# A change to a kernel

A Trainium2 kernel in Tile. Each change is traced through the code before it is run; then its result is given, and at the end why.

## The inputs

From the reference program:

~~~python
D_MODEL = 1024
BATCH = 1
SEQ = 1024
DEPTH = 2
HEAD_DIM = 64
NSA_HEADS = 8
NSA_KV_HEADS = 2
CMP_LEN = 32
CMP_STRIDE = 16
SEL_LEN = 64
SEL_TOPK = 16
NSA_WINDOW = 512
SWA_HEADS = 8
SWA_KV_HEADS = 2
SWA_WINDOW = 128
Q_BLOCK = 128
MLSTM_HEADS = 4
MLSTM_QK_DIM = 128
MLSTM_V_DIM = 256
MLSTM_CHUNK = 64
CONV_WIDTH = 4
FFN_HIDDEN = -(-8 * D_MODEL // (3 * 256)) * 256
RMS_EPS = 1e-6
NEG_INF = -1e30
FORCE_SCORE = 1e9
NSA_REP = NSA_HEADS // NSA_KV_HEADS
SWA_REP = SWA_HEADS // SWA_KV_HEADS
AB_SPLITS = (NSA_HEADS * HEAD_DIM,) + (NSA_KV_HEADS * HEAD_DIM,) * 6 + (NSA_HEADS * 3, SWA_HEADS * HEAD_DIM, SWA_KV_HEADS * HEAD_DIM, SWA_KV_HEADS * HEAD_DIM)
AB_IN = sum(AB_SPLITS)
AB_MIX = (NSA_HEADS + SWA_HEADS) * HEAD_DIM
C_SPLITS = (2 * MLSTM_HEADS * MLSTM_QK_DIM, MLSTM_HEADS * MLSTM_V_DIM, MLSTM_HEADS * MLSTM_V_DIM, MLSTM_HEADS, MLSTM_HEADS)
C_IN = sum(C_SPLITS)
C_MIX = MLSTM_HEADS * MLSTM_V_DIM
kernel_name = 'nsa_swasink_mlstm_hybrid'
~~~

The reference program's inputs, by name, type and shape:

~~~text
x: float32 [1, 1024, 1024]
norm_mix: float32 [2, 1024]
norm_ffn: float32 [2, 1024]
ffn_w_gate: float32 [2, 1024, 2816]
ffn_w_up: float32 [2, 1024, 2816]
ffn_w_down: float32 [2, 2816, 1024]
ab_w_in: float32 [1, 1024, 2072]
ab_gate_bias: float32 [1, 24]
nsa_pos_k: float32 [1, 32, 64]
nsa_pos_v: float32 [1, 32, 64]
nsa_cmp_k_w1: float32 [1, 2048, 64]
nsa_cmp_k_w2: float32 [1, 64, 64]
nsa_cmp_v_w1: float32 [1, 2048, 64]
nsa_cmp_v_w2: float32 [1, 64, 64]
swa_sinks: float32 [1, 8]
ab_w_out: float32 [1, 1024, 1024]
c_w_in: float32 [1, 1024, 3080]
c_conv_w: float32 [1, 4, 1024]
c_conv_b: float32 [1, 1024]
c_igate_bias: float32 [1, 4]
c_fgate_bias: float32 [1, 4]
c_w_out: float32 [1, 1024, 1024]
final_norm: float32 [1024]
~~~

## The kernel

This version passes the check below. Parts that the changes do not touch are left out, as marked.

~~~python
import numpy as np
import concourse.bass as bass
# ... lines 3 to 8 stand in the diff
OP = mybir.AluOpType
AX = mybir.AxisListType
PSUM = bass.MemoryType.PSUM
D, T, P, H5 = 1024, 1024, 128, 512
NC = D // P
# ... lines 14 to 20 stand in the diff
        self.tc, self.nc, self.a, self.out = tc, tc.nc, a, out
    def page(self, tag, name, dt=F32, w=H5):
        n = PAGES[tag]
# ... lines 24 to 32 stand in the diff
        self.wp = ctx.enter_context(tc.tile_pool(name="wp", bufs=2))
        self.pg = ctx.enter_context(tc.tile_pool(name="pg", bufs=1))
        self.sm = ctx.enter_context(tc.tile_pool(name="sm", bufs=4))
        self.ps = ctx.enter_context(tc.tile_pool(name="ps", bufs=4, space=PSUM))
        self.dr = ctx.enter_context(tc.tile_pool(name="dr", bufs=1, space=bass.MemoryType.DRAM))
    def consts(self):
        nc, a = self.nc, self.a
        self.ident = self.cst.tile([P, P], F32, name="ident")
# ... lines 41 to 50 left out
        at = 0
# ... lines 52 to 66 left out
    def v(self, name, i):
        c = self.col[name] + i
        return self.vec[:, c:c + 1]
    def hi_copy(self, out, in_, eng="pool"):
        nc = self.nc
        if eng == "pool":
            nc.gpsimd.tensor_scalar(out, in_, 1.0, 0.0, op0=OP.mult, op1=OP.add)
        elif eng == "act":
            nc.scalar.copy(out, in_)
        else:
            nc.vector.tensor_copy(out, in_)
    def lo_sub(self, out, in_, hi):
        self.nc.vector.tensor_tensor(out, in_, hi.bitcast(F32), op=OP.subtract)
    def load_w(self, src, kc, width=256):
        nc = self.nc
        st = self.wp.tile([P, 8, 256], F32, name="ws", tag="ws")
        nc.sync.dma_start(st[:, :kc, :width], src.rearrange("(k p) n -> p k n", p=P))
        return [st[:, :kc, i:min(i + P, width)] for i in range(0, width, P)]
    def split_w(self, st):
        nc = self.nc
        kc, n = st.shape[1], st.shape[2]
        w = self.wp.tile([P, 2, 8, P], F32R, name="whl", tag="whl")
        self.w_i = getattr(self, "w_i", 0) + 1
        self.hi_copy(w[:, 0, :kc, :n], st, "act" if self.w_i % 2 else "pool")
        self.lo_sub(w[:, 1, :kc, :n], st, w[:, 0, :kc, :n])
        return w
    def product(self, ps, w, xs, start=True, stop=True):
        nc = self.nc
        n = len(xs)
        for k, (xh, xl) in enumerate(xs):
            nc.tensor.matmul(ps, w[:, 0, k], xh, start=(start and k == 0), stop=False)
            nc.tensor.matmul(ps, w[:, 0, k], xl, start=False, stop=False)
            nc.tensor.matmul(ps, w[:, 1, k], xh, start=False, stop=(stop and k == n - 1))
    def norm_begin(self):
        self.xs = [[None] * NC for _ in range(2)]
        self.sq = [None, None]
# ... lines 103 to 109 left out
        self.xs[hf][c] = (xh, xl)
        self.square(h, hf)
    def square(self, h, hf):
        nc = self.nc
        if self.sq[hf] is None:
            self.sq[hf] = self.cst.tile([P, H5], F32, name="sqa", tag=f"rb{hf}", bufs=1)
# ... lines 116 to 123 left out
        for hf in range(2):
# ... lines 125 to 136 left out
    def times_r(self, out, ps, hf, scale=1.0):
        nc = self.nc
        if scale == 1.0:
            nc.vector.tensor_tensor(out, ps, self.rb[hf], op=OP.mult)
        else:
            nc.vector.scalar_tensor_tensor(out, ps, scale, self.rb[hf], op0=OP.mult, op1=OP.mult)
    def begin(self):
        nc, a = self.nc, self.a
# ... lines 145 to 162 stand in the diff
                self.norm_chunk(h, hf, c, "nm", 0)
        self.norm_end()
    def attn_consts(self):
        nc, a = self.nc, self.a
        self.mk = self.at.tile([P, 5, P], F32R, name="mk")
        mk = self.mk.bitcast(F32)
# ... lines 169 to 179 stand in the diff
            nc.gpsimd.affine_select(self.mk8, self.mk8, [[-1, 4]], OP.not_equal, 1.0, base=-4 * k,
                                    channel_multiplier=1)
        self.pat = self.at.tile([P, 3], F32, name="pat")
        nc.vector.memset(self.pat, 1.0)
        nc.gpsimd.affine_select(self.pat, self.pat, [[-8, 3]], OP.is_ge, 0.0, base=-64, channel_multiplier=1)
        nc.gpsimd.affine_select(self.pat, self.pat, [[8, 3]], OP.is_ge, 0.0, base=71, channel_multiplier=-1)
        self.sink = self.at.tile([P, 8], F32, name="sink")
        s = a["swa_sinks"]
        nc.sync.dma_start(self.sink, bass.AP(tensor=s.tensor, offset=s.offset, ap=[[0, P], [1, 8]]))
        self.gbias = self.at.tile([24, 1], F32, name="gbias")
        nc.sync.dma_start(self.gbias, self.flat(a["ab_gate_bias"]).rearrange("(p o) -> p o", o=1))
        self.lg = self.at.tile([P, 8, 24], F32, name="lg")
# ... lines 192 to 199 stand in the diff
            self.lo_sub(kb[0:64], kf[s], ka[s])
            i = br + 1 if br < 2 else 0
            nc.scalar.copy(kb[64:88], self.pat[64:88, i:i + 1].to_broadcast([24, H5]))
            self.K[br, g, hf] = (ka, kb)
    def build_v(self, vf, br, hf):
        nc = self.nc
        p = self.tmp_ps()
        for j in range(4):
# ... lines 208 to 214 stand in the diff
            self.V[br, g, hf] = vt
    def ab_in(self):
# ... lines 217 to 223 stand in the diff
            def f(ps, hf):
                q = self.page("w", "qf")
                self.times_r(q, ps, hf, 0.125)
                qh = self.page("w", "qh", F32R)
                ql = self.page("w", "ql", F32R)
# ... lines 229 to 235 stand in the diff
                kf = self.page("w", "kf")
                self.times_r(kf, ps, hf)
                self.build_k(kf, br, hf)
            return f
        def v_tile(br):
            def f(ps, hf):
                vf = self.page("w", "vf")
                self.times_r(vf, ps, hf)
                self.build_v(vf, br, hf)
            return f
        def c_tile(kv):
            def f(ps, hf):
                for g in range(2):
                    if hf == 0:
                        self.kvs[kv, g] = self.page("k", "kvs")
                    s = slice(64 * g, 64 * g + 64)
                    for q in range(2):
                        nc.vector.tensor_tensor(self.kvs[kv, g][64 * q:64 * q + 64, hf * 256:(hf + 1) * 256],
                                                ps[s, q::2], self.rb[hf][s, q::2], op=OP.mult)
                if hf:
                    self.compress(kv)
            return f
        def g_tile(ps, hf):
            z = self.page("w", "gz")[0:24]
            self.nc.vector.tensor_tensor(z, ps[0:24], self.rb[hf][0:24], op=OP.mult)
            nc.vector.tensor_scalar(z, z, self.gbias, None, op0=OP.add)
            self.log_sigmoid(z, z)
            p = self.tmp_ps()
# ... lines 264 to 276 stand in the diff
                nc.sync.dma_start(st[:, :, :width], w_in[:, c0:c0 + width].rearrange("(k p) n -> p k n", p=P))
                ws = [st[:, :, :P]]
            else:
                ws = self.load_w(w_in[:, c0:c0 + width], NC)
            for w, f in zip(ws, fs):
                w = self.split_w(w)
                for hf in range(2):
# ... lines 284 to 289 stand in the diff
        t = self.page("w", "lst")[0:n]
        nc.vector.scalar_tensor_tensor(t, z, -1.0, z, op0=OP.mult, op1=OP.min)
        nc.scalar.activation(t, t, AF.Exp)
        nc.scalar.activation(t, t, AF.Ln, bias=1.0)
        nc.vector.scalar_tensor_tensor(out, z, 0.0, t, op0=OP.min, op1=OP.subtract)
    def compress(self, kv):
        nc, a = self.nc, self.a
        nb = 63
        w1 = self.wp.tile([P, 16, 64], F32, name="cw1", tag="ws")
# ... lines 299 to 305 stand in the diff
        post = self.at.tile([P, 16], F32, name="post", tag=f"post{kv}")
        nc.vector.tensor_copy(post, pp[:, :16])
        ps = self.tmp_ps()
        for i in range(16):
            nc.tensor.matmul(ps[:64, 128:129], w1[:, i], post[:, i:i + 1], start=(i == 0), stop=(i == 15))
        bias = self.at.tile([64, 1], F32, name="cbias", tag=f"cbias{kv}")
        nc.vector.tensor_copy(bias, ps[:64, 128:129])
        for g in range(2):
# ... lines 314 to 319 left out
            po = self.tmp_ps()
            if kv == 0:
                nc.tensor.matmul(po[:64, :nb], w2, s, start=True, stop=True)
                ka = self.at.tile([P, P], F32R, name=f"kac{g}")
                kb = self.at.tile([P, P], F32R, name=f"kbc{g}")
# ... lines 325 to 331 left out
            else:
                nc.tensor.matmul(po[:nb, :64], s, w2, start=True, stop=True)
                vt = self.at.tile([P, P], F32R, name=f"vtc{g}")
                nc.vector.memset(vt.bitcast(F32), 0.0)
                nc.scalar.copy(vt[:nb, 0:64], po[:nb, :64])
                nc.vector.tensor_tensor(vt[:nb, 64:128], po[:nb, :64], vt[:nb, 0:64].bitcast(F32), op=OP.subtract)
                self.Vc[g] = vt
# ... lines 339 to 345 stand in the diff
                nc.tensor.matmul(p[:, at:at + n], qa[:, r * P:(r + 1) * P], ka, start=True, stop=False,
                                 skip_group_check=True)
                nc.tensor.matmul(p[:, at:at + n], qb[0:88, r * P:(r + 1) * P], kb[0:88], start=False, stop=True,
                                 skip_group_check=True)
                at += n
            s = p[:, :at]
# ... lines 352 to 354 left out
            else:
                sv = s.rearrange("p (a b) -> p a b", a=mask.shape[1]) if len(mask.shape) == 3 else s
# ... lines 357 to 359 left out
    def key_parts(self, br, g, lo, hi):
        out = []
        while lo <= hi:
            hf = lo // 4
            e = min(hi, hf * 4 + 3)
            ka, kb = self.K[br, g, hf]
            s = slice((lo % 4) * P, (e % 4 + 1) * P)
# ... lines 367 to 388 stand in the diff
            for br in range(2):
                c = slice(4 + 4 * br, 8 + 4 * br)
                first = 0 if br == 0 else max(0, n - 4)
                if two:
                    w = (4 - first) * P
                    self.scores_stats(qa, qb, self.key_parts(br, g, first, 3), w,
                                      None if br == 0 else mk[:, 0:w], nm[:, 0, c], ls[:, 0, c])
                    w = (n - 3) * P
                    self.scores_stats(qa, qb, self.key_parts(br, g, 4, n), w,
                                      mk[:, 640 - w:640], nm[:, 1, c], ls[:, 1, c])
                else:
# ... lines 400 to 405 stand in the diff
                m = sm[:, 0]
                nc.vector.tensor_tensor(m, nm[:, 0], nm[:, 1], op=OP.min)
                d = sm[:, 2:4]
                nc.vector.tensor_tensor(d, m[:, None, :].to_broadcast([P, 2, 12]), nm, op=OP.subtract)
                nc.scalar.activation(d, d, AF.Exp)
                nc.vector.tensor_mul(d, d, ls)
# ... lines 412 to 421 left out
            nc.vector.tensor_tensor(cc.rearrange("p (b r) -> p b r", b=3), lc.rearrange("p (b r) -> p b r", b=3),
                                    gate, op=OP.add)
        else:
            nb = 4
            st = self.sm.tile([P, 2, 4], F32, name="stb")
            nm, ls = st[:, 0], st[:, 1]
            first = max(0, n - 1)
# ... lines 429 to 434 stand in the diff
            nc.vector.scalar_tensor_tensor(m, sink, -1.0, nm, op0=OP.mult, op1=OP.min)
            d = sm[:, 1:3]
            nc.vector.tensor_sub(d[:, 0], m, nm)
            nc.vector.tensor_add(d[:, 1], m, sink)
            nc.scalar.activation(d, d, AF.Exp)
# ... lines 440 to 449 left out
        nc.vector.tensor_tensor(cv[:, :, 1], ccv, cv[:, :, 0].bitcast(F32), op=OP.subtract)
        p = self.tmp_ps("cps")
        nc.tensor.transpose(p[:rows, :P], ct[:, :rows].bitcast(F32), self.ident)
# ... lines 453 to 461 stand in the diff
                    edge = br == 1 and j == n - 4
                    m = self.mk[:, 4] if j == n else self.mk[:, 0] if edge else None
                    ka, kb = self.K[br, g, j // 4]
                    s = slice((j % 4) * P, (j % 4 + 1) * P)
                    todo.append((ka[:, s], kb[:, s], self.V[br, g, j // 4][:, s], m))
        else:
            for j in range(max(0, n - 1), n + 1):
                ka, kb = self.K[2, g, j // 4]
# ... lines 470 to 472 left out
        po = self.acc("po")
        idb = self.identr[:, None, :].to_broadcast([P, 4, P])
        for i, (ka, kb, vt, m) in enumerate(todo):
            sp = self.tmp_ps("st")
            nc.tensor.matmul(sp, ka, qa, start=True, stop=False)
# ... lines 478 to 523 stand in the diff
            ws = self.load_w(w_out[:, c2 * 256:(c2 + 1) * 256], NC)
            for i, w in enumerate(ws):
                c = c2 * 2 + i
                w = self.split_w(w)
                for hf in range(2):
                    h = self.page("h", "h")
                    nc.sync.dma_start(h, self.spill[c][:, hf * H5:(hf + 1) * H5])
                    ps = self.acc()
                    self.product(ps, w, xs[hf])
                    nc.vector.tensor_add(h, h, ps)
                    self.h[hf][c] = h
                    self.norm_chunk(h, hf, c, "nf", layer)
        self.norm_end()
    def ffn(self, layer, last):
# ... lines 538 to 543 stand in the diff
            for m in range(c0, c1, 2):
                wgs = self.load_w(wg[:, m * P:(m + 2) * P], NC)
                wus = self.load_w(wu[:, m * P:(m + 2) * P], NC)
                for i in range(2):
                    wgi, wui = self.split_w(wgs[i]), self.split_w(wus[i])
                    for hf in range(2):
# ... lines 550 to 561 left out
                        self.hi_copy(hh, u, "pool")
                        self.lo_sub(hl, u, hh)
                        hid[m + i, hf] = (hh, hl)
# ... lines 565 to 592 stand in the diff
        st = self.wp.tile([P, 8, 256], F32, name="ws", tag="ws")
        nc.vector.memset(st[:, :, :P], 0.0)
        for j in range(2):
            nc.sync.dma_start(st[:, :, 32 * j:32 * j + 4],
                              w_in[:, 3072 + 4 * j:3076 + 4 * j].rearrange("(k p) n -> p k n", p=P))
        w = self.split_w(st[:, :, :P])
        bias = self.ml.tile([4, 2], F32, name="gb")
        nc.sync.dma_start(bias[:, 0:1], self.flat(a["c_igate_bias"]).rearrange("(p o) -> p o", o=1))
        nc.sync.dma_start(bias[:, 1:2], self.flat(a["c_fgate_bias"]).rearrange("(p o) -> p o", o=1))
# ... lines 602 to 608 stand in the diff
        for hf in range(2):
            nc.vector.memset(rt[hf], 0.0)
            ps = self.acc()
            self.product(ps, w, self.xs[hf])
# ... lines 613 to 618 left out
            M = self.M[hf]
# ... lines 620 to 642 left out
        self.tcol = self.ml.tile([P, 8, 4, 4], F32, name="tcol")
        for hf in range(2):
            p = self.tmp_ps()
            for j in range(4):
                nc.tensor.transpose(p[:, j * P:(j + 1) * P], rt[hf][:, j * P:(j + 1) * P], self.ident)
            for j in range(4):
                nc.vector.tensor_copy(self.tcol[:, hf * 4 + j],
                                      p[:, j * P:(j + 1) * P].rearrange("p (k h) -> p k h", k=4)[:, :, 0:4])
# ... lines 651 to 657 stand in the diff
        for h in range(4):
            nc.tensor.matmul(p[:, h * 8:h * 8 + 8], sel[:, h], dec, start=True, stop=True)
        self.dec = self.ml.tile([P, 4, 8], F32, name="decb")
        nc.vector.tensor_copy(self.dec.rearrange("p a b -> p (a b)"), p[:, :32])
        self.sel = sel
    def c_body(self):
# ... lines 664 to 675 stand in the diff
                raw = self.page("w", "raw", w=515)
# ... lines 677 to 683 left out
                nc.vector.tensor_scalar(y, raw[:, 0:512], self.v("cw", m), None, op0=OP.mult)
                for j in range(1, 4):
                    nc.vector.scalar_tensor_tensor(y, raw[:, j:j + 512], self.v("cw", j * 8 + m), y,
                                                   op0=OP.mult, op1=OP.add)
                nc.scalar.activation(y, y, AF.Silu, bias=self.v("cb", m))
# ... lines 689 to 703 stand in the diff
                vf = self.page("w", "vf")
                self.times_r(vf, ps, hf)
                p = self.tmp_ps()
                for j in range(4):
                    nc.tensor.transpose(p[:, j * P:(j + 1) * P], vf[:, j * P:(j + 1) * P], self.ident)
# ... lines 709 to 749 stand in the diff
        s = slice(j * P, (j + 1) * P)
        if n == 0:
            self.C = {}
        if n < 7:
            pk = self.tmp_ps()
            for h in range(4):
                nc.tensor.transpose(pk[:, h * P:(h + 1) * P], self.qk[4 + h, hf][:, s], self.ident)
            kw = self.page("w", "kw")
# ... lines 758 to 770 stand in the diff
                nc.scalar.activation(num, pi, AF.Copy, scale=self.tcol[:, n, 1, h:h + 1])
                nc.vector.tensor_add(num, num, pn)
            else:
# ... lines 774 to 785 stand in the diff
                                                   self.dec[:, h, n:n + 1], pc, op0=OP.mult, op1=OP.add)
# ... lines 787 to 834 stand in the diff
            self.setup(ctx)
            self.consts()
            self.begin()
            self.mixer_ab()
# ... lines 839 to 852 stand in the diff
        arrays[f"in_{name}"] = x
        args[name] = nc.dram_tensor(f"in_{name}", x.shape, mybir.dt.from_np(x.dtype), kind="ExternalInput").ap()
    out = nc.dram_tensor("out", (1, T, D), F32, kind="ExternalOutput").ap()
# ... lines 856 to 859 left out
~~~

## The check

Each version is built for the chip and then run in the instruction-level simulator with its race detector on. The run must end, and the outputs must be finite and agree with the reference within bounds. A version can fail by a data race, a semaphore race, a deadlock, NaN or inf, wrong values, a read of memory that it has not written, or a refusal by the build. The simulator fills memory that was never written with NaN and refuses most reads of bytes that still belong to an earlier tile. Tile gives a tile its slot at its first write; tiles of one tag take their slots in the order in which the code first writes them, while other ready work may be reordered; a deadlock over slots is found when the kernel is built. The race detector takes semaphore waits and drains, with what follows from them, as order. Queue order serves between TensorE's matmuls and transposes, except in the row-tile case below; on another engine it does not order a compute instruction's write after an earlier compute instruction's read, whatever the distance. It also counts as data races, when nothing orders them, two engines on one PSUM bank and 32-partition quadrant, reads included; two matmuls from different row tiles of one tiling mode into one bank and quadrant; and two Pool instructions in which different Q7 cores both read or both write the same 16 partitions, the cores being counted from each operand's start partition. A wait on an engine's compute instruction covers its earlier compute instructions. Most reads of SBUF or PSUM bytes last written under another tensor's name are refused, padding included.

## Change 1, to the kernel above

~~~diff
--- before.py
+++ after.py
@@ -3,6 +3,7 @@
 import concourse.tile as tile
 from concourse import mybir
 from concourse.masks import make_identity
+from itertools import chain
 F32 = mybir.dt.float32
 F32R = mybir.dt.float32r
 AF = mybir.ActivationFunctionType
@@ -14,7 +15,8 @@
 FFN = 2816
 NEG = -1e30
 EPS = 1e-6
-PAGES = {"x": 32, "h": 16, "k": 20, "w": 14}
+ORDER = (3, 2, 1, 0)
+PAGES = {"x": 32, "h": 16, "k": 20, "w": 10, "q": 8}
 PAGE = 516
 class Net:
     def __init__(self, tc, a, out):
@@ -24,9 +26,9 @@
         t = self.pg.tile([P, H5 if tag in "xh" else PAGE], dt, name=name, tag=tag, bufs=n)
         return t[:, :w]
     def acc(self, name="acc"):
-        return self.ps.tile([P, H5], F32, name=name, tag="acc")
+        return self.ps.tile([P, H5], F32, name=name, tag="acc", bufs=2)
     def tmp_ps(self, name="tp"):
-        return self.ps.tile([P, H5], F32, name=name, tag="tp")
+        return self.ps.tile([P, H5], F32, name=name, tag="tp", bufs=3)
     def setup(self, ctx):
         tc, nc = self.tc, self.nc
         self.cst = ctx.enter_context(tc.tile_pool(name="cst", bufs=1))
@@ -145,18 +147,17 @@
         self.spill = self.dr.tile([NC, P, T], F32, name="spill")
         self.norm_begin()
         x = a["x"].rearrange("b t d -> (b t) d")
+        xt = {}
         for hf in range(2):
-            xt = []
             for i in range(2):
-                st = self.wp.tile([P, 8, 256], F32, name="ws", tag="ws")
-                sv = st.rearrange("p a b -> p (a b)").rearrange("p (t d) -> p t d", t=2)
-                r = hf * H5 + i * 256
-                nc.sync.dma_start(sv, x[r:r + 256].rearrange("(t p) d -> p t d", p=P))
-                xt += [sv[:, 0], sv[:, 1]]
+                for j in range(4):
+                    t = xt[hf, i, j] = self.page("k", "xt")
+                    nc.sync.dma_start(t, x[hf * H5 + j * P:hf * H5 + (j + 1) * P, i * H5:(i + 1) * H5])
+        for hf in range(2):
             for c in range(NC):
                 p = self.tmp_ps()
                 for j in range(4):
-                    nc.tensor.transpose(p[:, j * P:(j + 1) * P], xt[j][:, c * P:(c + 1) * P], self.ident)
+                    nc.tensor.transpose(p[:, j * P:(j + 1) * P], xt[hf, c // 4, j][:, c % 4 * P:(c % 4 + 1) * P], self.ident)
                 h = self.page("h", "h0")
                 nc.scalar.copy(h, p)
                 nc.sync.dma_start(self.spill[c][:, hf * H5:(hf + 1) * H5], h)
@@ -169,11 +170,10 @@
         nc.vector.memset(mk, 0.0)
         nc.gpsimd.affine_select(self.mk[:, 0], mk[:, 0], [[1, P]], OP.is_gt, NEG, base=0, channel_multiplier=-1)
         nc.gpsimd.affine_select(self.mk[:, 4], mk[:, 4], [[-1, P]], OP.is_ge, NEG, base=0, channel_multiplier=1)
-        self.mkc = self.at.tile([P, 8, P], F32R, name="mkc")
+        self.mkc = self.at.tile([P, 184], F32R, name="mkc")
         mkc = self.mkc.bitcast(F32)
         nc.vector.memset(mkc, 0.0)
-        nc.gpsimd.affine_select(self.mkc, mkc, [[P, 8], [-16, P]], OP.is_ge, NEG, base=-31, channel_multiplier=1)
-        nc.gpsimd.affine_select(self.mkc, mkc, [[0, 8], [-1, P]], OP.is_ge, NEG, base=62, channel_multiplier=0)
+        nc.gpsimd.affine_select(self.mkc, mkc, [[-16, 184]], OP.is_ge, NEG, base=56 * 16 - 31, channel_multiplier=1)
         self.mk8 = self.at.tile([24, 4], F32, name="mk8")
         nc.vector.memset(self.mk8, 0.0)
         for k in range(6):
@@ -192,8 +192,8 @@
     def build_k(self, kf, br, hf):
         nc = self.nc
         for g in range(2):
-            ka = self.page("h" if br < 2 else "k", "ka", F32R)
-            kb = self.page("h" if br < 2 else "k", "kb", F32R)
+            ka = self.page("h" if br < 2 else "x", "ka", F32R)
+            kb = self.page("h" if br < 2 else "x", "kb", F32R)
             s = slice(64 * g, 64 * g + 64)
             self.hi_copy(ka[0:64], kf[s], "pool")
             self.hi_copy(ka[64:128], kf[s], "act")
@@ -208,7 +208,7 @@
             nc.tensor.transpose(p[:, j * P:(j + 1) * P], vf[:, j * P:(j + 1) * P], self.ident)
         pv = p.rearrange("p (j g d) -> p j g d", j=4, g=2)
         for g in range(2):
-            vt = self.page("k", "vt", F32R)
+            vt = self.page("k" if br < 2 else "x", "vt", F32R)[:, :H5]
             vv = vt.rearrange("p (j h d) -> p j h d", j=4, h=2)
             nc.scalar.copy(vv[:, :, 0], pv[:, :, g])
             nc.vector.tensor_tensor(vv[:, :, 1], pv[:, :, g], vv[:, :, 0].bitcast(F32), op=OP.subtract)
@@ -217,7 +217,7 @@
         nc, a = self.nc, self.a
         w_in = a["ab_w_in"][0]
         self.K, self.V = {}, {}
-        self.qs = self.dr.tile([2, 2, H5, T], F32, name="qs")
+        self.qs = self.dr.tile([2, 8, 2, 64, T], F32, name="qs")
         self.kvs = {}
         QA, KC, VC, KS, VS, KW, VW, G, QB, KB, VB = (0, 512, 640, 768, 896, 1024, 1152, 1280, 1304, 1816, 1944)
         def q_tile(kind, mt):
@@ -229,7 +229,7 @@
                 self.hi_copy(qh, q, "act")
                 self.lo_sub(ql, q, qh)
                 for i, t in enumerate((qh, ql)):
-                    nc.sync.dma_start(self.qs[kind, i, mt * P:(mt + 1) * P, hf * H5:(hf + 1) * H5], t.bitcast(F32))
+                    nc.sync.dma_start(self.qs[kind, 2 * mt:2 * mt + 2, i, :, hf * H5:(hf + 1) * H5], t.bitcast(F32))
             return f
         def k_tile(br):
             def f(ps, hf):
@@ -264,13 +264,7 @@
             for j in range(4):
                 nc.tensor.transpose(p[:, j * 24:j * 24 + 24], z[:, j * P:(j + 1) * P], self.ident[:24, :24])
             nc.vector.tensor_copy(self.lg[:, hf * 4:hf * 4 + 4].rearrange("p a b -> p (a b)"), p[:, :96])
-        plan = [(KC, 256, [c_tile(0), c_tile(1)]),
-                (QB, 256, [q_tile(1, 0), q_tile(1, 1)]), (QB + 256, 256, [q_tile(1, 2), q_tile(1, 3)]),
-                (KB, 256, [k_tile(2), v_tile(2)]),
-                (G, 24, [g_tile]),
-                (QA, 256, [q_tile(0, 0), q_tile(0, 1)]), (QA + 256, 256, [q_tile(0, 2), q_tile(0, 3)]),
-                (KS, 256, [k_tile(0), v_tile(0)]), (KW, 256, [k_tile(1), v_tile(1)])]
-        for c0, width, fs in plan:
+        def part(c0, width, fs):
             if width < P:
                 st = self.wp.tile([P, 8, 256], F32, name="ws", tag="ws")
                 nc.vector.memset(st[:, :, :P], 0.0)
@@ -284,6 +278,12 @@
                     ps = self.acc()
                     self.product(ps, w, self.xs[hf])
                     f(ps, hf)
+                yield
+        first = [(KC, 256, [c_tile(0), c_tile(1)]), (KS, 256, [k_tile(0), v_tile(0)]),
+                 (KW, 256, [k_tile(1), v_tile(1)]), (G, 24, [g_tile]), (QA, 256, [q_tile(0, 0), q_tile(0, 1)])]
+        second = [(QA + 256, 256, [q_tile(0, 2), q_tile(0, 3)]), (QB, 256, [q_tile(1, 0), q_tile(1, 1)]),
+                  (QB + 256, 256, [q_tile(1, 2), q_tile(1, 3)]), (KB, 256, [k_tile(2), v_tile(2)])]
+        return [chain(*[part(*x) for x in xs]) for xs in (first, second)]
     def log_sigmoid(self, out, z):
         nc = self.nc
         n, w = z.shape[0], z.free_size() if hasattr(z, "free_size") else z.shape[1]
@@ -299,7 +299,7 @@
         nc.sync.dma_start(w1, a["nsa_cmp_k_w1" if kv == 0 else "nsa_cmp_v_w1"][0].rearrange("(i q) e -> q i e", q=P))
         w2 = self.at.tile([64, 64], F32, name="cw2", tag=f"cw2{kv}")
         nc.sync.dma_start(w2, a["nsa_cmp_k_w2" if kv == 0 else "nsa_cmp_v_w2"][0])
-        pos = self.at.tile([16, P], F32, name="pos", tag=f"pos{kv}")
+        pos = self.page("w", "pos")[0:16, 0:P]
         nc.sync.dma_start(pos, a["nsa_pos_k" if kv == 0 else "nsa_pos_v"][0].rearrange("(i q) d -> i (q d)", q=2))
         pp = self.tmp_ps()
         nc.tensor.transpose(pp[:, :16], pos, self.ident[:16, :16])
@@ -339,7 +339,7 @@
     def scores_stats(self, qa, qb, parts, width, mask, nm, ls):
         nc = self.nc
         for r in range(4):
-            p = self.tmp_ps("sps")
+            p = self.ps.tile([P, H5], F32, name="sps", tag="ts", bufs=3)
             at = 0
             for ka, kb in parts:
                 n = ka.shape[1]
@@ -367,22 +367,24 @@
             out.append((ka[:, s], kb[:, s]))
             lo = e + 1
         return out
-    def block(self, kind, g, n):
+    def block(self, kind, g, n, big):
         nc = self.nc
         hf, nn = divmod(n, 4)
-        qa = self.page("x", "qa", F32R)
-        qb = self.page("x", "qb", F32R)
-        for i, dst in enumerate((qa[0:64], qa[64:128], qb[0:64])):
-            src = self.qs[kind, i % 2, g * 256:(g + 1) * 256, n * P:(n + 1) * P]
-            nc.sync.dma_start(dst.bitcast(F32).rearrange("d (r q) -> d r q", r=4), src.rearrange("(r d) q -> d r q", d=64))
+        qa = self.page("q", "qa", F32R)
+        qb = self.page("q", "qb", F32R)
+        src = self.qs[kind, 4 * g:4 * g + 4, :, :, n * P:(n + 1) * P]
+        nc.sync.dma_start(qa.bitcast(F32).rearrange("p (r q) -> p r q", r=4), src.rearrange("r i d q -> (i d) r q"))
+        nc.sync.dma_start(qb[0:64].bitcast(F32).rearrange("p (r q) -> p r q", r=4),
+                          src[:, 0].rearrange("r d q -> d r q"))
         nc.gpsimd.memset(qb[64:128].bitcast(F32), 0.0)
+        yield
         mk = self.mk.bitcast(F32).rearrange("p a b -> p (a b)")
         if kind == 0:
             st = self.sm.tile([P, 2, 2, 12], F32, name="st")
             nm, ls = st[:, 0], st[:, 1]
             two = n >= 4
             self.scores_stats(qa, qb, [(self.Kc[g][0][:, :64], self.Kc[g][1][:, :64])], 64,
-                              self.mkc.bitcast(F32)[:, n, :64], nm[:, 0, 0:4], ls[:, 0, 0:4])
+                              self.mkc.bitcast(F32)[:, 56 - 8 * n:120 - 8 * n], nm[:, 0, 0:4], ls[:, 0, 0:4])
             if two:
                 nc.vector.memset(nm[:, 1, 0:4], 1e20)
                 nc.vector.memset(ls[:, 1, 0:4], 0.0)
@@ -400,6 +402,7 @@
                     w = (n + 1) * P
                     self.scores_stats(qa, qb, self.key_parts(br, g, 0, n), w,
                                       mk[:, 640 - w:640], nm[:, 0, c], ls[:, 0, c])
+            yield
             nb = 12
             sm = self.sm.tile([P, 4, 12], F32, name="stc")
             if two:
@@ -429,6 +432,7 @@
             w = (n - first + 1) * P
             m3 = self.mk.bitcast(F32)
             self.scores_stats(qa, qb, self.key_parts(2, g, first, n), w, m3[:, 0:5:4] if n else m3[:, 4], nm, ls)
+            yield
             sm = self.sm.tile([P, 4, 4], F32, name="stcb")
             sink = self.sink[:, g * 4:(g + 1) * 4]
             m = sm[:, 0]
@@ -453,9 +457,10 @@
         nc.vector.tensor_tensor(qb[64:64 + rows].rearrange("p (r q) -> p r q", r=4),
                                 p[:rows, None, :P].to_broadcast([rows, 4, P]), self.mk8[:rows, :, None].to_broadcast([rows, 4, P]),
                                 op=OP.mult)
+        yield
         todo = []
         if kind == 0:
-            todo.append((self.Kc[g][0], self.Kc[g][1], self.Vc[g], self.mkc[:, n]))
+            todo.append((self.Kc[g][0], self.Kc[g][1], self.Vc[g], self.mkc[:, 56 - 8 * n:184 - 8 * n]))
             for br in range(2):
                 first = 0 if br == 0 else max(0, n - 4)
                 for j in range(first, n + 1):
@@ -478,46 +483,58 @@
             nc.tensor.matmul(sp, kb[0:88], qb[0:88], start=False, stop=m is None)
             if m is not None:
                 nc.tensor.matmul(sp.rearrange("p (r q) -> p r q", r=4), m, idb, start=False, stop=True)
-            e = self.page("w", "e")
+            e = self.page(big, "e")
             nc.scalar.activation(e, sp, AF.Exp)
-            eh = self.page("w", "eh", F32R)
-            el = self.page("w", "el", F32R)
+            eh = self.page(big, "eh", F32R)
+            el = self.page(big, "el", F32R)
             self.hi_copy(eh, e, "pool")
             self.lo_sub(el, e, eh)
             nc.tensor.matmul(po, vt, eh, start=(i == 0), stop=False)
             nc.tensor.matmul(po, vt, el, start=False, stop=(i == len(todo) - 1))
         t = self.page("w", "ot")
         nc.scalar.copy(t[0:64], po[64:128])
-        for r in range(4):
-            c = kind * 4 + 2 * g + r // 2
-            if (c, hf) not in self.o:
-                self.o[c, hf] = self.page("x", "o")
-            half = slice(64 * (r % 2), 64 * (r % 2) + 64)
-            nc.vector.tensor_tensor(self.o[c, hf][half, nn * P:(nn + 1) * P], po[0:64, r * P:(r + 1) * P],
-                                    t[0:64, r * P:(r + 1) * P], op=OP.add)
+        nc.vector.tensor_tensor(t[0:64], po[0:64], t[0:64], op=OP.add)
+        o = self.page("w", "o", F32R)
+        nc.scalar.copy(o[0:64], t[0:64])
+        self.lo_sub(o[64:128], t[0:64], o[0:64])
+        h0 = kind * 8 + 4 * g
+        nc.sync.dma_start(self.os[h0:h0 + 4, :, :, n * P:(n + 1) * P].rearrange("r i d q -> (i d) r q"),
+                          o.bitcast(F32).rearrange("p (r q) -> p r q", r=4))
+    def blocks(self, todo):
+        live = [None] * 4
+        for b in list(todo) + [None] * 3:
+            live = [self.block(*b) if b else None] + live[:3]
+            for i in ORDER:
+                if live[i]:
+                    next(live[i], None)
+            yield
     def mixer_ab(self):
         nc, tc = self.nc, self.tc
         self.Kc, self.Vc, self.o = {}, {}, {}
         with tc.tile_pool(name="at", bufs=1) as self.at:
             self.attn_consts()
-            self.ab_in()
+            self.os = self.dr.tile([16, 2, 64, T], F32, name="os")
+            first, second = self.ab_in()
+            for _ in first:
+                pass
             with tc.issue_after(self.last_silu.ins):
                 nc.scalar.preload_act_table_set("natural_log_exp_and_others")
-            for kind in (1, 0):
-                for g in range(2):
-                    for n in range(8):
-                        self.block(kind, g, n)
-        self.mix_out(self.a["ab_w_out"][0], 0)
-    def mix_out(self, w_out, layer):
-        nc = self.nc
+            todo = [(0, 0, n, "k") for n in range(8)]
+            for n in range(8):
+                todo += [(0, 1, n, "x"), (1, 0, n, "x"), (1, 1, n, "x")]
+            for _ in self.blocks(todo):
+                next(second, None)
         xs = [[None] * NC for _ in range(2)]
-        for hf in range(2):
-            for c in range(NC):
-                oh = self.page("k" if hf == 0 or c < 2 else "x", "oh", F32R)
-                ol = self.page("k" if hf == 0 or c < 2 else "x", "ol", F32R)
-                self.hi_copy(oh, self.o[c, hf], "pool")
-                self.lo_sub(ol, self.o[c, hf], oh)
-                xs[hf][c] = (oh, ol)
+        for c in (0, 1, 4, 5, 6, 7, 2, 3):
+            for hf in range(2):
+                xs[hf][c] = []
+                for i in range(2):
+                    t = self.page("x" if c in (0, 1, 4) else "k", "oh", F32R)
+                    nc.sync.dma_start(t.bitcast(F32), self.os[2 * c:2 * c + 2, i, :, hf * H5:(hf + 1) * H5])
+                    xs[hf][c].append(t)
+        self.mix_out(self.a["ab_w_out"][0], 0, xs)
+    def mix_out(self, w_out, layer, xs):
+        nc = self.nc
         self.norm_begin()
         self.h = [[None] * NC for _ in range(2)]
         for c2 in range(4):
@@ -538,6 +555,7 @@
         nc, a = self.nc, self.a
         wg, wu, wd = (a[f"ffn_w_{n}"][layer] for n in ("gate", "up", "down"))
         xs = self.xs
+        self.hg = {}
         groups = [(i, min(i + 4, 22)) for i in range(0, 22, 4)]
         for c0, c1 in groups:
             hid = {}
@@ -565,28 +583,40 @@
             final = c1 == 22
             if final:
                 self.norm_begin()
-            for c2 in range(4):
-                ws = self.load_w(wd[c0 * P:c1 * P, c2 * 256:(c2 + 1) * 256], c1 - c0)
-                for i, w in enumerate(ws):
-                    c = c2 * 2 + i
-                    w = self.split_w(w)
-                    for hf in range(2):
-                        ps = self.acc()
-                        self.product(ps, w, [hid[k, hf] for k in range(c0, c1)])
-                        h = self.h[hf][c]
-                        nc.vector.tensor_add(h, h, ps)
-                        if final:
-                            if last:
+            for hfs in ((0,), (1,)) if final and last else ((0, 1),):
+                for c2 in range(4):
+                    ws = self.load_w(wd[c0 * P:c1 * P, c2 * 256:(c2 + 1) * 256], c1 - c0)
+                    for i, w in enumerate(ws):
+                        c = c2 * 2 + i
+                        w = self.split_w(w)
+                        for hf in hfs:
+                            ps = self.acc()
+                            self.product(ps, w, [hid[k, hf] for k in range(c0, c1)])
+                            h = self.h[hf][c]
+                            nc.vector.tensor_add(h, h, ps)
+                            if final and last:
                                 self.square(h, hf)
-                            else:
+                                t = self.hg[hf, c] = self.page("x", "hg")
+                                nc.gpsimd.tensor_scalar(t, h, self.v("fin", c), 0.0, op0=OP.mult, op1=OP.add)
+                            elif final:
                                 nc.sync.dma_start(self.spill[c][:, hf * H5:(hf + 1) * H5], h)
                                 self.norm_chunk(h, hf, c, "nm", layer + 1)
+                if len(hfs) == 1:
+                    self.finish(hfs[0])
         if not last:
             self.norm_end()
     def mixer_c(self):
         with self.tc.tile_pool(name="ml", bufs=1) as self.ml:
             self.c_body()
-        self.mix_out(self.a["c_w_out"][0], 1)
+        xs = [[None] * NC for _ in range(2)]
+        for hf in range(2):
+            for c in range(NC):
+                oh = self.page("k" if hf == 0 or c < 2 else "x", "oh", F32R)
+                ol = self.page("k" if hf == 0 or c < 2 else "x", "ol", F32R)
+                self.hi_copy(oh, self.o[c, hf], "pool")
+                self.lo_sub(ol, self.o[c, hf], oh)
+                xs[hf][c] = (oh, ol)
+        self.mix_out(self.a["c_w_out"][0], 1, xs)
     def c_gates(self):
         nc, a = self.nc, self.a
         w_in = a["c_w_in"][0]
@@ -602,7 +632,7 @@
         rt = [self.page("k", "rt") for _ in range(2)]
         row = lambda name: [self.page("w", name)[0:4] for _ in range(2)]
         zi, lf, bc, u = row("zi"), row("lf"), row("bc"), row("u")
-        self.M = [self.ml.tile([4, H5], F32, name=f"M{hf}") for hf in range(2)]
+        self.M = [self.page("q", f"M{hf}")[0:4] for hf in range(2)]
         mp = self.ml.tile([4, 8], F32, name="mp")
         mL = self.ml.tile([4, 8], F32, name="mL")
         nc.vector.memset(mp[:, 0:1], 0.0)
@@ -651,7 +681,7 @@
         dec = self.ml.tile([4, 8], F32, name="dec")
         nc.vector.tensor_sub(dec, mp, mL)
         nc.scalar.activation(dec, dec, AF.Exp)
-        sel = self.ml.tile([4, 4, P], F32, name="sel")
+        sel = self.page("q", "sel")[0:4].rearrange("p (a b) -> p a b", a=4)
         nc.vector.memset(sel, 0.0)
         nc.gpsimd.affine_select(sel, sel, [[-1, 4], [0, P]], OP.not_equal, 1.0, base=0, channel_multiplier=1)
         p = self.tmp_ps()
@@ -664,12 +694,9 @@
         nc, a = self.nc, self.a
         w_in = a["c_w_in"][0]
         self.c_gates()
-        self.qk = {}
-        for m in range(8):
-            if m % 2 == 0:
-                ws = self.load_w(w_in[:, m * P:(m + 2) * P], NC)
+        self.qk, self.va, self.o = {}, {}, {}
+        def qk_tile(w, m):
             raws = []
-            w = self.split_w(ws[m % 2])
             for hf in range(2):
                 ps = self.acc()
                 self.product(ps, w, self.xs[hf])
@@ -689,15 +716,11 @@
                 if m >= 4:
                     nc.gpsimd.tensor_scalar(y, y, 128.0 ** -0.5, 0.0, op0=OP.mult, op1=OP.add)
                 self.qk[m, hf] = y
-        self.va = {}
         for n in range(8):
             for i in range(2):
                 self.va[n, i] = self.page("k", "va", w=PAGE).rearrange("p (h d) -> p h d", h=2)
                 nc.gpsimd.memset(self.va[n, i][:, :, 256:257], 1.0)
-        for m in range(8):
-            if m % 2 == 0:
-                ws = self.load_w(w_in[:, 1024 + m * P:1024 + (m + 2) * P], NC)
-            w = self.split_w(ws[m % 2])
+        def v_tile(w, m):
             for hf in range(2):
                 ps = self.acc()
                 self.product(ps, w, self.xs[hf])
@@ -709,41 +732,48 @@
                 for j in range(4):
                     dst = self.va[hf * 4 + j, m // 4][:, (m // 2) % 2, (m % 2) * P:(m % 2 + 1) * P]
                     nc.scalar.copy(dst, p[:, j * P:(j + 1) * P])
+        for m in range(0, 8, 2):
+            for c0, f in ((0, qk_tile), (1024, v_tile)):
+                ws = self.load_w(w_in[:, c0 + m * P:c0 + (m + 2) * P], NC)
+                for i in range(2):
+                    f(self.split_w(ws[i]), m + i)
         self.ogs = self.dr.tile([NC, P, T], F32, name="ogs")
-        for m in range(8):
-            if m % 2 == 0:
-                ws = self.load_w(w_in[:, 2048 + m * P:2048 + (m + 2) * P], NC)
-            w = self.split_w(ws[m % 2])
-            for hf in range(2):
-                ps = self.acc()
-                self.product(ps, w, self.xs[hf])
-                og = self.page("w", "og")
-                self.times_r(og, ps, hf)
-                nc.scalar.activation(og, og, AF.Sigmoid)
-                nc.sync.dma_start(self.ogs[m][:, hf * H5:(hf + 1) * H5], og)
-        self.o = {}
-        pt = {}
         for hf in range(2):
-            for h in range(4):
-                p = self.tmp_ps()
-                nc.tensor.matmul(p, self.sel[:, h], self.M[hf], start=True, stop=True)
-                e = self.page("x", "e")
-                for j in range(4):
-                    n = hf * 4 + j
-                    s = slice(j * P, (j + 1) * P)
-                    nc.vector.tensor_scalar(e[:, s], p[:, s], self.tcol[:, n, 0, h:h + 1], 0.0,
-                                            op0=OP.subtract, op1=OP.max)
-                nc.scalar.activation(e, e, AF.Exp, scale=-1.0)
-                ev = e.rearrange("p (c t) -> p c t", c=4)
-                nc.gpsimd.affine_select(ev, ev, [[0, 4], [1, P]], OP.is_ge, 0.0, base=0, channel_multiplier=-1)
-                ps = self.tmp_ps()
-                for j in range(4):
-                    s = slice(j * P, (j + 1) * P)
-                    nc.tensor.matmul(ps[:, s], self.qk[4 + h, hf][:, s], self.qk[h, hf][:, s], start=True, stop=True)
-                nc.vector.tensor_mul(e, ps, e)
-                pt[hf, h] = e
+            pt = self.c_intra(hf)
+            nums = []
             for j in range(4):
-                self.c_chunk(hf, j, pt)
+                nums.append(self.c_chunk(hf, j, pt))
+                ws = self.load_w(w_in[:, 2048 + 2 * j * P:2048 + (2 * j + 2) * P], NC)
+                for i in range(2):
+                    ps = self.acc()
+                    self.product(ps, self.split_w(ws[i]), self.xs[hf])
+                    og = self.page("q", "og")
+                    self.times_r(og, ps, hf)
+                    nc.scalar.activation(og, og, AF.Sigmoid)
+                    nc.sync.dma_start(self.ogs[2 * j + i][:, hf * H5:(hf + 1) * H5], og)
+            for j in range(4):
+                self.c_gate(hf, j, nums[j])
+    def c_intra(self, hf):
+        nc = self.nc
+        pt = []
+        for h in range(4):
+            p = self.tmp_ps()
+            nc.tensor.matmul(p, self.sel[:, h], self.M[hf], start=True, stop=True)
+            e = self.page("k" if hf == 0 else "x", "e")
+            for j in range(4):
+                s = slice(j * P, (j + 1) * P)
+                nc.vector.tensor_scalar(e[:, s], p[:, s], self.tcol[:, hf * 4 + j, 0, h:h + 1], 0.0,
+                                        op0=OP.subtract, op1=OP.max)
+            nc.scalar.activation(e, e, AF.Exp, scale=-1.0)
+            ev = e.rearrange("p (c t) -> p c t", c=4)
+            nc.gpsimd.affine_select(ev, ev, [[0, 4], [1, P]], OP.is_ge, 0.0, base=0, channel_multiplier=-1)
+            ps = self.tmp_ps()
+            for j in range(4):
+                s = slice(j * P, (j + 1) * P)
+                nc.tensor.matmul(ps[:, s], self.qk[4 + h, hf][:, s], self.qk[h, hf][:, s], start=True, stop=True)
+            nc.vector.tensor_mul(e, ps, e)
+            pt.append(e)
+        return pt
     def c_chunk(self, hf, j, pt):
         nc = self.nc
         n = hf * 4 + j
@@ -758,13 +788,13 @@
             for h in range(4):
                 nc.scalar.activation(kw[:, h * P:(h + 1) * P], pk[:, h * P:(h + 1) * P], AF.Copy,
                                      scale=self.tcol[:, n, 3, h:h + 1])
-        nums = []
+        nums = [self.page("w", "num", w=PAGE) for _ in range(2)]
         den = self.sm.tile([P, 2, 4], F32, name="den")
         for h in range(4):
             va = self.va[n, h // 2][:, h % 2, 0:257]
             pn = self.acc("pn")[:, :257]
-            nc.tensor.matmul(pn, pt[hf, h][:, s], va, start=True, stop=True)
-            num = self.page("w", "num", w=257)
+            nc.tensor.matmul(pn, pt[h][:, s], va, start=True, stop=True)
+            num = nums[h // 2][:, h % 2 * 258:h % 2 * 258 + 257]
             if n:
                 pi = self.tmp_ps()[:, :257]
                 nc.tensor.matmul(pi, self.qk[h, hf][:, s], self.C[h][:, 0:257], start=True, stop=True)
@@ -774,12 +804,13 @@
                 nc.vector.tensor_copy(num, pn)
             nc.vector.scalar_tensor_tensor(den[:, 0, h:h + 1], num[:, 256:257], -1.0, num[:, 256:257],
                                            op0=OP.mult, op1=OP.max)
-            nums.append(num)
             if n < 7:
                 pc = self.tmp_ps()[:, :257]
                 nc.tensor.matmul(pc, kw[:, h * P:(h + 1) * P], va, start=True, stop=True)
                 if n == 0:
-                    self.C[h] = self.ml.tile([P, 258], F32, name=f"C{h}")
+                    if h % 2 == 0:
+                        cp = self.page("q", "C", w=PAGE)
+                    self.C[h] = cp[:, h % 2 * 258:h % 2 * 258 + 258]
                     nc.vector.tensor_copy(self.C[h][:, 0:257], pc)
                 else:
                     nc.vector.scalar_tensor_tensor(self.C[h][:, 0:257], self.C[h][:, 0:257],
@@ -787,48 +818,52 @@
         nc.vector.tensor_tensor(den[:, 1], den[:, 0], self.tcol[:, n, 2], op=OP.max)
         nc.vector.reciprocal(den[:, 1], den[:, 1])
         for h in range(4):
-            nc.vector.tensor_scalar(nums[h][:, 0:256], nums[h][:, 0:256], den[:, 1, h:h + 1], None, op0=OP.mult)
+            num = nums[h // 2][:, h % 2 * 258:h % 2 * 258 + 256]
+            nc.vector.tensor_scalar(num, num, den[:, 1, h:h + 1], None, op0=OP.mult)
+        return nums
+    def c_gate(self, hf, j, nums):
+        nc = self.nc
+        n = hf * 4 + j
+        s = slice(j * P, (j + 1) * P)
         og = self.wp.tile([P, NC, P], F32, name="ogt", tag="ws")
         nc.sync.dma_start(og, self.ogs[:, :, n * P:(n + 1) * P].rearrange("c p t -> p c t"))
         for half in range(2):
             p = self.tmp_ps()
             for i in range(4):
                 c = half * 4 + i
-                nc.tensor.transpose(p[:, i * P:(i + 1) * P], nums[c // 2][:, (c % 2) * P:(c % 2 + 1) * P], self.ident)
+                at = (c // 2) % 2 * 258 + c % 2 * P
+                nc.tensor.transpose(p[:, i * P:(i + 1) * P], nums[c // 4][:, at:at + P], self.ident)
             for i in range(4):
                 c = half * 4 + i
                 if (c, hf) not in self.o:
                     self.o[c, hf] = self.page("x", "oc")
                 nc.vector.tensor_tensor(self.o[c, hf][:, s], p[:, i * P:(i + 1) * P], og[:, c], op=OP.mult)
-    def finish(self):
+    def finish(self, hf):
         nc = self.nc
         ones1 = self.ones[:, 0:1]
         p = self.acc("fin")
-        for n in range(8):
-            nc.tensor.matmul(p[:, n:n + 1], self.sq[n // 4][:, (n % 4) * P:(n % 4 + 1) * P], ones1, start=True, stop=True)
-        sm = self.cst.tile([P, 3, 8], F32, name="fr")
+        for j in range(4):
+            nc.tensor.matmul(p[:, j:j + 1], self.sq[hf][:, j * P:(j + 1) * P], ones1, start=True, stop=True)
+        sm = self.sm.tile([P, 3, 4], F32, name="fr", bufs=1)
         m, r0, r = sm[:, 0], sm[:, 1], sm[:, 2]
-        nc.vector.tensor_scalar(m, p[:, :8], 1.0 / D, EPS, op0=OP.mult, op1=OP.add)
+        nc.vector.tensor_scalar(m, p[:, :4], 1.0 / D, EPS, op0=OP.mult, op1=OP.add)
         nc.scalar.activation(r0, m, AF.Ln)
         nc.scalar.activation(r0, r0, AF.Exp, scale=-0.5)
         nc.vector.tensor_mul(m, m, r0)
         nc.vector.scalar_tensor_tensor(m, m, -0.5, r0, op0=OP.mult, op1=OP.mult)
         nc.vector.scalar_tensor_tensor(r, m, 1.5, r0, op0=OP.add, op1=OP.mult)
-        hg = {}
-        for hf in range(2):
-            for c in range(NC):
-                t = self.page("x", "hg")
-                nc.gpsimd.tensor_scalar(t, self.h[hf][c], self.v("fin", c), 0.0, op0=OP.mult, op1=OP.add)
-                hg[hf, c] = t
-        for n in range(8):
-            o = self.page("k", "out0"), self.page("k", "out1")
+        for j in range(4):
+            n = hf * 4 + j
             for i in range(2):
+                o = self.page("k", "out")
                 pt = self.tmp_ps()
-                for j in range(4):
-                    nc.tensor.transpose(pt[:, j * P:(j + 1) * P],
-                                        hg[n // 4, i * 4 + j][:, (n % 4) * P:(n % 4 + 1) * P], self.ident)
-                nc.scalar.activation(o[i], pt, AF.Copy, scale=r[:, n:n + 1])
-                nc.sync.dma_start(self.out[0, n * P:(n + 1) * P, i * H5:(i + 1) * H5], o[i])
+                for q in range(4):
+                    nc.tensor.transpose(pt[:, q * P:(q + 1) * P], self.hg[hf, i * 4 + q][:, j * P:(j + 1) * P], self.ident)
+                if i:
+                    nc.scalar.activation(o, pt, AF.Copy, scale=r[:, j:j + 1])
+                else:
+                    nc.vector.tensor_scalar(o, pt, r[:, j:j + 1], None, op0=OP.mult)
+                nc.sync.dma_start(self.out[0, n * P:(n + 1) * P, i * H5:(i + 1) * H5], o)
     def run(self):
         from contextlib import ExitStack
         with ExitStack() as ctx:
@@ -839,14 +874,13 @@
             self.ffn(0, False)
             self.mixer_c()
             self.ffn(1, True)
-            self.finish()
 _INS = ["x", "norm_mix", "norm_ffn", "ffn_w_gate", "ffn_w_up", "ffn_w_down", "ab_w_in", "ab_gate_bias", "nsa_pos_k",
         "nsa_pos_v", "nsa_cmp_k_w1", "nsa_cmp_k_w2", "nsa_cmp_v_w1", "nsa_cmp_v_w2", "swa_sinks", "ab_w_out", "c_w_in",
         "c_conv_w", "c_conv_b", "c_igate_bias", "c_fgate_bias", "c_w_out", "final_norm"]
 def kernel(**inputs):
     import concourse.bacc as bacc
     from concourse.bass_utils import run_bass_kernel_spmd
-    nc = bacc.Bacc("TRN2", target_bir_lowering=False, num_devices=1, dynamic_dma_scratch_size=4096)
+    nc = bacc.Bacc("TRN2", target_bir_lowering=False, num_devices=1, dynamic_dma_scratch_size=2048)
     arrays, args = {}, {}
     for name in _INS:
         x = np.ascontiguousarray(inputs[name])
~~~

### Trace

1. Hunks in order.
   - PSUM tags become `acc` 2, `tp` 3 and a new `ts` 3. Pages become x 32, h 16, k 20, w 10 (was 14) and a new q 8.
   - `begin` loads x into 16 `k` pages.
   - `mkc` shrinks to [P,184].
   - K/V of branch 2 move to `x`.
   - `qs` is [2,8,2,64,T].
   - `ab_in` returns two generators, and `pos` becomes a `w` page.
   - `block` is a four-stage generator with qa/qb on `q` and exponentials on `big`. Outputs go to the DRAM tile `os` and come back as `oh`.
   - The last FFN group runs per half and calls `finish(hf)`.
   - `M`, `sel`, `C` and `og` use `q`. Numerators are paired in `w` pages. Output gates are computed between chunks.
   - The DMA scratch is halved.

2. PSUM: does it fit? 2+3+3 tiles of 512 fp32, one bank each, make 8 banks, which is the bank count in the Trainium skill's PSUM page. Nested holders: `c_chunk` holds pk, then one pi or pc, within 3 `tp`. The printed `compress` lines hold pp, ps and po, at most 3. `acc` is held singly by the printed product users and by `po`. FFN lines 550-561 are left out.

3. SBUF: pages grow by 4×2080 = 8320 bytes per partition (2064 padded to a multiple of 32). `mkc` gives back 3360, the two `pos` tiles 1024, and the scratch argument falls by 2048. The `ml` pool loses M, sel and C (about 10 KiB). Net growth in the attention phase is under 2 KiB. The total cannot be formed, since `consts` is left out.

4. `begin`: `xt[hf, i, j]` holds rows hf*512+j*128 and columns i*512 onward. c=5 reads `xt[hf,1,j]` at columns 128:256, which is column 640 of x, right. 16 `k` pages plus 4 kvs pages equal 20, and xt is released by its transposes.

5. `mkc`: does the sliding slice match? The predicate is 865 − 16x + p ≥ 0. With x = 56−8n+c it gives 128n + p − 31 − 16c, the former expression. The removed second select masked c ≥ 63. At n=7, c=63 the value is p − 143, negative for every p < 128, so masked still. n=0 slices 56:184 and n=7 slices 0:128, both inside 184. The stats slice is 64 wide and stays two-dimensional.

6. Branch 2 on `x`: is there a slot cycle? All 32 `x` pages hold `self.xs`. `k_tile(2)` at hf=0 wants four `x` pages before `v_tile(2)` has read xs. Those writes wait for the v products. The v products need `ws` (loaded once for both tiles), `whl` (2 slots) and `acc`. `acc` is freed by `times_r` into kf/vf, which are `w` pages: kf0, kf1, vf0, vf1 plus a block's ot and o make 6 of 10. None of these needs an `x` page, and other ready work may pass the blocked copies. After the hf=0 v product 16 pages free up, against 12 wanted. No cycle.

7. Interleaving: does any block read too early? `first` runs whole: Kc, Vc, K/V of branches 0 and 1, the gates, and heads 0-3. Each iteration of `blocks` then advances `second` one tile: q(0,2), q(0,3), four kind-1 tiles, k(2) after iteration 6, v(2) after iteration 7. Block index 8, (0,1,0,"x"), loads at iteration 8, and index 9, (1,0,0), at iteration 9. Their heads and K[2], V[2] are already written in the code. The first `e` on `x` comes at iteration 11. Branch-2 K/V hold 12, leaving 20. The `k` blocks have 20−8 = 12 pages. Thirty-two blocks plus three Nones bring block 31 to its last stage.

8. `q` rotation: each block takes two pages over four stages, and `ORDER` runs the oldest first. Block b needs the pages of block b−4, finished in the preceding iteration. `qb[64:128]` is memset before stage 1, so `qb[0:88]` is written. `st` spans stages 1 and 2, one live of four in code order.

9. DRAM layouts: `qs[kind, 2*mt:2*mt+2, i, :, ...]` is [2,64,512], given a [128,512] tile; element order agrees (head, then d). The ranks differ. The Trainium skill does not say whether a builder accepts that; its DMA page warns against a non-leading SBUF dimension stepping partitions, and the printed SBUF operand is a plain tile. This stays a doubt. `"r i d q -> (i d) r q"` merges i (stride 64T) and d (stride T) legally. It puts hi in partitions 0-63 and lo in 64-127 of `qa`, as the three former copies did; `qb` gets hi from `src[:, 0]`.

10. Block output: `t` takes po[64:128], then po[0:64] is added, one PSUM input. `o[0:64]` and `o[64:128]` are both written, their inputs starting at partition 0. Head 8*kind+4g+r is chunk c = head//2, so `os[2*c:2*c+2, i]` gives the old channel order. The loads are ordered after the stores through the `os` tile.

11. `mix_out` after attention: c in (0,1,4) takes 12 `x` pages, the others 20 `k`. `norm_chunk` has 20 `x` pages until the products end. Its late writes wait for the c=7 products, which need `h` pages and `acc`; `tensor_add` frees `acc`, not the blocked copies. Lines 103-109 are left out.

12. mLSTM pages.
   - `w`: c_gates holds zi, lf, bc and u, 8 pages, plus `lst`, 9 of 10; lines 613-642 are partly left out. A half keeps 8 num pages plus one kw, 9. In half 1 the next num waits for `c_gate` of half 0, which stands earlier.
   - `q`: M0, M1, sel and two C pages make 5, leaving 3 for og.
   - `k`: 16 va plus 4 `e`, once the two rt are transposed, is exactly 20.
   - `x`: xs[0] is last read by half 0's og products. Then 8 `oc` and 4 `e` fit in 16. Half 1's remaining `oc` wait for xs[1], read before `c_gate`.

13. Paired columns: numerators sit at 0:257 and 258:515 of 516. In `c_gate`, c=7 uses nums[1] at 258+128 = 386:514, head 3's second half. C pairs are written at n=0 on 0:257, the range read later. `sel` on 512 columns splits into 4×128.

14. `finish(hf)`: every `square(h, hf)` for that half precedes it. hg needs 16 `x` pages after gate/up have read xs. `out` rotates through free `k` pages, freed by its store. `fr` with one buffer waits for half 0's last scaling. `tensor_scalar` reads PSUM on VectorE, which is legal.

15. Weighing: no slot cycle, unwritten read or wrong index follows from the printed lines. The riskiest new access is branch-2 `ka` taking `x` pages while xs still lives; it is closed because the v products need only `ws`, `whl`, `acc` and `w`. Remaining doubts are the unseen SBUF total, the unseen `w` use, and the [2,64,512] DMA shapes. The forecast is a pass.

Verdict before the run: it passes the check (chance of passing: 73 in 100).

### Result

The version passed the check.

## Why change 1 passed

A near version deadlocked:

~~~text
DeadlockException: Deadlock detected!
Tile h_6508 (needed by I-6509, InstDMACopy from kernel.py::547) is waiting for a slot of tag 'h' (without tag= or offset=, a tile's tag is its name) of pool 'pg' (bufs=16); all of that tag's slots are held by ka_759, ka_765, ka_798, ka_804, ka_921, ka_927, ka_960, ka_966, kb_760, kb_766, kb_799, kb_805, kb_922, kb_928, kb_961, kb_967.
Tile qa_3468 (needed by I-3470, InstDMACopy from kernel.py::376) is waiting for a slot of tag 'q' of pool 'pg' (bufs=8); all of that tag's slots are held by qa_2241, qa_2544, qa_2884, qa_3231, qb_2242, qb_2545, qb_2885, qb_3232.
[cut]
~~~

From that version to this one:

~~~diff
--- before.py
+++ after.py
@@ -193,6 +193,6 @@
         nc = self.nc
         for g in range(2):
-            ka = self.page("h" if br < 2 else "k", "ka", F32R)
-            kb = self.page("h" if br < 2 else "k", "kb", F32R)
+            ka = self.page("h" if br < 2 else "x", "ka", F32R)
+            kb = self.page("h" if br < 2 else "x", "kb", F32R)
             s = slice(64 * g, 64 * g + 64)
             self.hi_copy(ka[0:64], kf[s], "pool")
@@ -209,5 +209,5 @@
         pv = p.rearrange("p (j g d) -> p j g d", j=4, g=2)
         for g in range(2):
-            vt = self.page("k", "vt", F32R)
+            vt = self.page("k" if br < 2 else "x", "vt", F32R)[:, :H5]
             vv = vt.rearrange("p (j h d) -> p j h d", j=4, h=2)
             nc.scalar.copy(vv[:, :, 0], pv[:, :, g])
~~~

The tightest place is the `k` tag, 20 pages. `V` of branches 0 and 1 keeps 8 until block 7, the last `(0, 0, n, "k")`, has read its half, and blocks `(0, 0, n, "k")` take `e`, `eh` and `el` there. `self.page("h" if br < 2 else "x", "ka", F32R)`, its `kb` twin and the `vt` line put branch 2's 8 + 4 pages on `x`. So `k` keeps 12 free, and `x` keeps 20 once `xs` is read.

The near version had those 12 on `k`: 8 + 8 + 4 = 20. `next(second, None)` writes branch 2's keys after iteration 6 and its values after iteration 7. Block 4's last stage, at iteration 7, still finds 4 pages; block 5's, at iteration 8, finds none. Branch 2's pages live until the kind 1 blocks and the `V` pages until block 7 or later, all of which stand behind it.

The printed message fits: `qa_3468` waits while four `qa` and four `qb` hold `q`, likely blocks 5 to 8 with block 9 waiting. `h_6508` waits on branch 0 and 1 keys. The `k` entry is likely in the cut part.

The rule is the stated slot order, first writes in code order within a tag, plus the message. Before the change, `e = self.page("w", "e")` kept exponentials off `k`, so a full `k` did no harm there. Not run: either hunk alone.

On a chip. No chip run of this version is shown, and a pass in the simulator leaves that open.

The trace in hindsight. Step 7 decided it: branch 2 on `x` leaves 20 there, and `k` keeps 20 − 8 = 12, which is the count the near version loses. Step 6 closed the matching risk on `x`: 16 pages of `xs[0]` free against 12 wanted. Step 15 ranked that `x` access as riskiest; the near run shows `k` exhaustion as the closer danger. The pass settles, for the check, step 9's doubt on the [2,64,512] DMA operands and step 3's space total. Steps 2, 11, 12 and 14 lean partly on left-out lines.

To carry over. When exponentials or other rotating tiles move onto a page tag that also holds long-lived tiles, count the holders at each point in code order, interleaved generators included, and check that enough slots remain until the holders' last reader.
